# A change to a kernel

A Trainium2 kernel in raw Bass. Each change is traced through the code before it is run; then its result is given, and at the end why.

## The inputs

From the reference program:

~~~python
D_MODEL = 1024
BATCH = 1
SEQ = 128
DEPTH = 1
DEC_BATCH = 1
DEC_SEQ = 512
PAST_LEN = 256
GRID_W = 64
D_ATTN = D_MODEL // 2
HEAD_DIM = 64
N_HEADS_A = D_ATTN // HEAD_DIM
WIN_ROWS = 8
WIN_COLS = 16
D_POOL = D_MODEL // 4
POOL_WINDOWS = (2, 4, 8, 16)
POOL_GROUP_DIM = D_POOL // len(POOL_WINDOWS)
D_CONV = D_MODEL // 4
CONV_WIDTH = 31
D_MIX = D_ATTN + D_POOL + D_CONV
D_IN = 3 * D_ATTN + D_POOL + 2 * D_CONV
N_EXPERTS = 16
N_GROUPS = 4
EXPERTS_PER_GROUP = N_EXPERTS // N_GROUPS
TOP_K = 2
D_FF = 512
EPS = 1e-6
kernel_name = "hybrid_natten_pool_conformer_moe_diffusion_step"
_drawn_inputs = setup_inputs
def setup_inputs(seed: int = 0) -> dict:
    key = jax.random.key(seed)
    ks = jax.random.split(key, 32)
    def nrm(k, shape, s):
        return jax.random.normal(k, shape, jnp.float32) * s
    return {
        "x_prompt": nrm(ks[0], (BATCH, SEQ, D_MODEL), 1.0),
        "x_sample": nrm(ks[1], (DEC_BATCH, DEC_SEQ, D_MODEL), 1.0),
        "cache_k": nrm(ks[2], (DEC_BATCH, DEPTH, PAST_LEN, N_HEADS_A, HEAD_DIM), 1.0),
        "cache_v": nrm(ks[3], (DEC_BATCH, DEPTH, PAST_LEN, N_HEADS_A, HEAD_DIM), 1.0),
        "c": nrm(ks[4], (DEC_BATCH, D_MODEL), 1.0),
        "c_ctx": nrm(ks[5], (D_MODEL,), 1.0),
        "w_ada": nrm(ks[6], (DEPTH, D_MODEL, 6 * D_MODEL), 0.5 * D_MODEL ** -0.5),
        "b_ada": nrm(ks[7], (DEPTH, 6 * D_MODEL), 0.02),
        "norm1_g": 1.0 + nrm(ks[8], (DEPTH, D_MODEL), 0.1),
        "norm2_g": 1.0 + nrm(ks[9], (DEPTH, D_MODEL), 0.1),
        "w_in": nrm(ks[10], (DEPTH, D_MODEL, D_IN), D_MODEL ** -0.5),
        "w_out": nrm(ks[11], (DEPTH, D_MIX, D_MODEL), D_MIX ** -0.5),
        "rpb": nrm(ks[12], (DEPTH, N_HEADS_A, 2 * WIN_ROWS - 1, 2 * WIN_COLS - 1), 0.1),
        "pool_w": nrm(ks[13], (DEPTH, len(POOL_WINDOWS), POOL_GROUP_DIM, POOL_GROUP_DIM), POOL_GROUP_DIM ** -0.5),
        "pool_scale": 1.0 + nrm(ks[14], (DEPTH, D_POOL), 0.1),
        "conv_w": nrm(ks[15], (DEPTH, CONV_WIDTH, D_CONV), CONV_WIDTH ** -0.5),
        "conv_b": nrm(ks[16], (DEPTH, D_CONV), 0.02),
        "conv_ln_g": 1.0 + nrm(ks[17], (DEPTH, D_CONV), 0.1),
        "conv_ln_b": nrm(ks[18], (DEPTH, D_CONV), 0.02),
        "conv_pw_w": nrm(ks[19], (DEPTH, D_CONV, D_CONV), D_CONV ** -0.5),
        "conv_pw_b": nrm(ks[20], (DEPTH, D_CONV), 0.02),
        "w_router": nrm(ks[21], (D_MODEL, N_EXPERTS), D_MODEL ** -0.5),
        "b_router": nrm(ks[22], (N_EXPERTS,), 0.01),
        "moe_w_gate": nrm(ks[23], (DEPTH, N_EXPERTS, D_MODEL, D_FF), D_MODEL ** -0.5),
        "moe_w_up": nrm(ks[24], (DEPTH, N_EXPERTS, D_MODEL, D_FF), D_MODEL ** -0.5),
        "moe_w_down": nrm(ks[25], (DEPTH, N_EXPERTS, D_FF, D_MODEL), D_FF ** -0.5),
        "final_g": 1.0 + nrm(ks[26], (D_MODEL,), 0.1),
    }
def setup_inputs(seed=0):
    import zlib
    import numpy as np
    out = dict(_drawn_inputs(seed))
    spreads = {}
    factors = {'cache_k': 3.01,
     'rpb': 8.0,
     'pool_scale': 2.688,
     'conv_b': 6.061,
     'conv_ln_g': 2.879,
     'conv_ln_b': 6.258,
     'conv_pw_b': 8.0}
    for name, (base, spread) in spreads.items():
        noise = np.random.default_rng([zlib.crc32(name.encode()), seed]).standard_normal(out[name].shape)
        drawn = base * np.exp(spread * noise) if base else spread * noise
        out[name] = __import__('jax').numpy.asarray(drawn.astype(out[name].dtype))
    for name, factor in factors.items():
        out[name] = (out[name] * factor).astype(out[name].dtype)
    return out
~~~

## The kernel

This version passes the check below. Parts that the changes do not touch are left out, as marked.

~~~python
from contextlib import ExitStack
import numpy as np
import concourse.bass as bass
from concourse import mybir
from concourse.alu_op_type import AluOpType as ALU
ACT = mybir.ActivationFunctionType
F32 = mybir.dt.float32
U32 = mybir.dt.uint32
I32 = mybir.dt.int32
AX = mybir.AxisListType
P = 128
D = 1024
KD = D // P
NCTX = 128
NLAT = 512
NTOK = NLAT + NCTX
TT = NTOK // P
ROWS, COLS = 8, 64
G, GC = 8, 8
H, DH = 8, 64
DA = H * DH
PAST = 256
WR, WC = 8, 16
NE, NG, EPG = 16, 4, 4
DFF = 512
FC = DFF // P
TAPS = 31
HALO = TAPS // 2
EPS = 1e-6
NEG = -1e30
PADP = 8
LP = NLAT + 2 * PADP + NCTX + 2 * PADP
LC = NLAT + 2 * HALO + NCTX + 2 * HALO
CTXP = NLAT + 2 * PADP
CTXC = NLAT + 2 * HALO
NACC = LC - 2 * HALO
CAP = [P] * 6 + [96] * 6 + [64] * 4
EXTRA = 32
WIDE = 2
VISIT = [0, 1, 12, 2, 6, 7, 13, 3, 8, 9, 14, 4, 10, 11, 15, 5]
def most_overflow():
    left, n = 2 * NTOK, 0
    for least in sorted(c + 1 + EXTRA * (p == WIDE) for p, c in enumerate(CAP)) + [P] * (2 * NTOK // P):
        if left < least:
            return n
        left, n = left - least, n + 1
MAXOV = most_overflow()
MAXOV += MAXOV % 2
NT = NE + MAXOV + 2
# ... lines 50 to 56 stand in the diff
CO, _o = {}, 0
for _n, _w in CW:
    CO[_n] = (_o, _o + _w)
    _o += _w
CWID = _o
VR = [("c_ctx", 8), ("c", 8), ("norm1_g", 8), ("b_ada", 48)]
VR2 = [("norm2_g", 8), ("pool_scale", 2), ("conv_b", 2), ("conv_ln_g", 2), ("conv_ln_b", 2), ("conv_pw_b", 2)]
VO, _o = {}, 0
for _n, _w in VR:
    VO[_n] = (_o, _w)
    _o += _w
NVEC = _o
_o = 2 * TAPS
for _n, _w in VR2:
    VO[_n] = (_o, _w)
    _o += _w
NCW = _o
def shape_constants():
    c = np.zeros((P, CWID), np.float32)
    def put(name, v):
        c[:, CO[name][0]:CO[name][1]] = v
    p = np.arange(P)
    put("ident", np.eye(P))
    put("tri", p[:, None] < p[None, :])
    put("ones", 1.0)
    put("iota", p[None, :])
    put("tok", p[:, None] + P * np.arange(TT)[None, :])
    put("tie", (np.arange(4)[None, :] < np.arange(4)[:, None]).reshape(1, 16))
    e = np.ones((P, 2, 2, 8))
    w_of = np.array([[2, 4], [8, 16]])
    for ch in range(2):
        for half in range(2):
            w = w_of[ch, half]
            for i in range(8):
                e[64 * half:64 * half + 64, ch, 0, i] = w / min(w, i + w // 2)
                e[64 * half:64 * half + 64, ch, 1, i] = w / min(w, 8 - i + w // 2)
    put("edge", e.reshape(P, 32))
    put("invw", 1.0 / w_of.T[p // 64])
    put("cols2", 0.0)
    put("fold", p[:, None] % 32 == np.arange(16)[None, :])
    put("thr", P * np.arange(8)[None, :])
    gq, qc = p // 64, p % 64 // 8
    k = np.arange(256)
    gk, kc = k // 64, k % 64 // 8
    m = np.zeros((P, 3, 256))
    for v, t in enumerate((0, 1, 3)):
        qcol = (2 * t + gq) * 8 + qc
        kcol = (2 * t - 1 + gk) * 8 + kc
        cs = np.clip(qcol - WC // 2, 0, COLS - WC)
        ok = (kcol[None] >= cs[:, None]) & (kcol[None] < cs[:, None] + WC) & (kcol[None] >= 0) & (kcol[None] < COLS)
        m[:, v] = np.where(ok, 0.0, NEG)
    put("mask", m.reshape(P, 768))
    return c
def fill_plan(evacuation):
    plan = [(("vec",), "D")]
    turned = [(("xT", i, h), "AD"[h]) for i in range(TT) for h in range(2)]
    plan += turned[0:6] + [(("ada", 0), "A")] + turned[6:] + [(("adT", 0), "A"), (("ada", 2), "A"), (("adT", 2), "A")]
    plan += [(("cw",), "D")]
    for j in (1, 3):
        plan += [(("ada", j), "A"), (("adT", j), "A")]
    plan += [(("pa", m), "A") for m in range(4)] + [(("pac",), "A"), (("ada", 4), "A")]
    plan += [(("g", m), "A") for m in range(2)] + [(("gc",), "A"), (("adT", 4), "A"), (("ada", 5), "A")]
    plan += [(("q", m), "A") for m in range(4)] + [(("qc",), "A"), (("adT", 5), "A"), (("ada", 6), "A")]
    plan += [(("ck", i), "A") for i in range(2)]
    plan += [(("k", m), "A") for m in range(4)] + [(("kc",), "A"), (("adT", 6), "A"), (("ada", 7), "A")]
    plan += [(("mu",), "D"), (("muc",), "D")]
    plan += [(("v", m), "A") for m in range(2)] + [(("var",), "D"), (("varc",), "D")]
    plan += [(("v", m), "A") for m in range(2, 4)] + [(("vc",), "A"), (("adT", 7), "A"), (("ada", 8), "A")]
    plan += [(("ko",), "A"), (("pl", 0), "A"), (("pl", 1), "A"), (("plc",), "A"), (("adT", 8), "A")]
    for j in range(STEPS):
        scores = [(("S", 2 * j + u), "A") for u in range(2) if j < PAIRS]
        turned = [(("PT", 2 * j - 2 + u), "A") for u in range(2) if 1 <= j < PAIRS + 1]
        others = [(key, "D" if key[0] in ("Sc", "wo") else "A") for key in BESIDE.get(j, ())]
        plan += turned + scores + others if evacuation or j >= PAIRS else scores + turned + others
        if j >= 5 and j % 4 == 1:
            plan.append((("R", j // 4 - 1), "D"))
    plan += [(("PTc", 0), "A"), (("PTc", 1), "A"), (("wo", 0, 1), "D"), (("wo", 1, 0), "D"), (("aT", 4), "A")]
    for i in range(1, TT + LAG):
        if 1 < i < TT:
            plan.append((("wo", i, 0), "D"))
# ... lines 137 to 174 left out
def build(nc, t):
# ... lines 176 to 180 left out
    bank = [ctx.enter_context(nc.psum_tensor(f"bank{i}", [P, 512], F32)) for i in range(8)]
# ... lines 182 to 188 left out
    vecT = sb("vecT", [P, NVEC])
    cwT = sb("cwT", [P, NCW])
    cond = sb("cond", [P, KD, 32])
    adr = sb("adr", [P, P])
    mod = sb("mod", [P, 6, 2, KD])
    poolw = sb("poolw", [P, 2, P])
    pww = sb("pww", [P, 2, 256])
    wrb = sb("wrb", [P, (KD + 1) * NE])
    st = sb("st", [P, 3, 32])
    ss = sb("ss", [P, 3, TT])
    ridx = sb("ridx", [P, NT], U32)
    gi = sb("gi", [P, 2], U32)
    slot_u = sb("slot_u", [P, 2, TT], U32)
    wts = sb("wts", [P, 2, TT])
    oi = sb("oi", [P, 36], I32)
    wr = wrb[:, 0:KD * NE].rearrange("p (k n) -> p k n", k=KD)
    br = wrb[:, KD * NE:]
    def K(name):
        return cst[:, CO[name][0]:CO[name][1]]
    def V(name):
        return (vecT if name in dict(VR) else cwT)[:, VO[name][0]:VO[name][0] + VO[name][1]]
    ident = K("ident")
    hT = ra[:, :].rearrange("p (k n) -> p k n", k=KD)
    bc = ra[:, 0:4096].rearrange("p (b n) -> p b n", b=4)
    cuts, o = [], 0
    for n in (4 * NTOK, 4 * 640, 4 * PAST, 4 * NCTX, 4 * 520, 520, 2 * 520, 512, H * 256, 1024, 2048, 1024):
        cuts.append(rb[:, o:o + n])
        o += n
    assert o <= 16984
    qT, kT, kcT, kpT = (v.rearrange("p (m n) -> p m n", m=4) for v in cuts[0:4])
    vl = cuts[4].rearrange("p (j h e) -> p j h e", j=4, h=H)
    vp = cuts[5].rearrange("p (h e) -> p h e", h=H)
    vc = cuts[6].rearrange("p (j h e) -> p j h e", j=2, h=H)
    at = cuts[7]
    raw = cuts[8].rearrange("p (h r w) -> p h r w", h=H, r=8)
    bm = cuts[9].rearrange("p (b n) -> p b n", b=4)
    pr = cuts[10].rearrange("p (b n) -> p b n", b=4)
    pts = cuts[11].rearrange("p (b n) -> p b n", b=2)
    hT0 = cuts[9].rearrange("p (k n) -> p k n", k=KD)
    ckr = cuts[10][:, 0:1024].rearrange("p (j n) -> p j n", j=2)
    odd = rb[:, 0:12288].rearrange("p (q n) -> p q n", q=3)
    bc2 = rb[:, 12288:14336].rearrange("p (b n) -> p b n", b=2)
    h2 = rb[:, 14336:16384].rearrange("p (b n) -> p b n", b=2)
    rowhot = rb[:, 12288:12288 + 10 * P].rearrange("p (b n) -> p b n", b=10)
    tilehot = rb[:, 13568:13568 + 10 * NT].rearrange("p (b n) -> p b n", b=10)
    firsthot = rb[:, 14100:14110].rearrange("p (a e) -> p a e", e=2)
    before = rb[:, 13568 + 10 * NT:13568 + 10 * NT + (TT + 1) * NE]
    up, s1, s2 = (rc[:, i * 2 * LP:(i + 1) * 2 * LP].rearrange("p (m n) -> p m n", m=2) for i in range(3))
    mT = rc[:, :].rearrange("p (k n) -> p k n", k=KD)
    xn = re[:, 0:2048].rearrange("p (b n) -> p b n", b=2)
    junk = re[:, 2048:3072]
    junk2 = ra[:, 4096:5120]
    e0, e1, e2, e3 = 2 * LC, 2 * LC + 2 * NTOK, 2 * LC + 2 * NTOK + 2 * NACC, 2 * LC + 4 * NTOK + 2 * NACC
    yc = re[:, 0:e0].rearrange("p (m n) -> p m n", m=2)
    sg = re[:, e0:e1].rearrange("p (m n) -> p m n", m=2)
    acc = re[:, e1:e2].rearrange("p (m n) -> p m n", m=2)
    df = re[:, e2:e3].rearrange("p (m n) -> p m n", m=2)
    rs = re[:, 0:NTOK]
    mrow = re[0:48, 5312:5440]
    vrow, cwrow, rprow = re[:, 5000:5128], re[:, 5128:5256], re[:, 5256:5304]
    h2T = re[:, 0:5120].rearrange("p (k n) -> p k n", k=KD)
    xg = rc[:, 0:2048].rearrange("p (b n) -> p b n", b=2)
    xt = rc[:, 2048:4096].rearrange("p (b k n) -> p b k n", b=2, k=KD)
    hid = rc[:, 4096:5120].rearrange("p (b n) -> p b n", b=2)
    yo = re[:, 0:2048].rearrange("p (b n) -> p b n", b=2)
    gs = re[:, 2048:3072].rearrange("p (b n) -> p b n", b=2)
    hidT = re[:, 3072:4096].rearrange("p (b n) -> p b n", b=2)
    wset = [[slots[:, s, :] for s in EVEN], [odd[:, q, :] for q in range(3)]]
    fy = slots[:, :, :].rearrange("p a b -> p (a b)")[:, 0:2 * TT * D].rearrange("p (c k n) -> p c k n", c=TT, k=2)
    xg2 = ra[0:EXTRA, 3072:4096]
    xt2 = ra[:, 4096:4352].rearrange("p (k n) -> p k n", k=KD)
    gs2, hid2, hidT2, yo2 = ra[:, 4352:4480], ra[:, 4480:4608], ra[:, 4608:4736], ra[:, 4736:4992]
    diag = rb[:, 14336:14336 + 2 * TT * P].rearrange("p (k c n) -> p k c n", k=2, c=TT)
    picked = rb[:, 15616:15616 + NTOK]
    ylast = ra[:, 3072:4096]
    pa_, pb_ = ra[:, 4096:4416], ra[:, 4416:4736]
    rw = re[:, 5120:5440]
    S = {n: sem(n) for n in """cst_in rest_in w3_in vec_in cw_in small_in poolw_in cachek_in cachev_in rpb_in rpad_out rwin_out raw_in bc_in bc2_in
        psum_full evac_a evac_d cond_zero cond_ready ssq_ready ms_ready sqrt_ready xn_ready mod_ready h_ready h0_ready
        pads_ready rpad_ready ones_ready tap_done df_ready sq_ready sd_ready yn_ready
# ... lines 269 to 275 stand in the diff
    w_odd = [sem(f"w_odd{i}") for i in range(3)]
    x_in = [sem(f"x_in{i}") for i in range(TT)]
    h2_out = [sem(f"h2_out{i}") for i in range(2)]
    xg_in = [sem(f"xg_in{i}") for i in range(2)]
    y_out = [sem(f"y_out{i}") for i in range(2)]
    fy_in = [sem(f"fy_in{i}") for i in range(TT)]
    def chained(eng, name):
        n = [0]
        def link(ins):
            n[0] += 1
            ins.then_inc(S[name], 1)
            eng.wait_ge(S[name], n[0])
        return link
    def filled(eng, *key):
        eng.wait_ge(S["psum_full"], NTH[key] + 1)
        return bank[BANK[key]]
    def emptied(eng, *key):
        eng.wait_ge(S["evac_a" if WHO[key] == "A" else "evac_d"], TURN[key])
    def group(ap):
        return ap.rearrange("p (r g c) -> p g c r", r=ROWS, g=G)
    def ungroup(ap):
        return ap.rearrange("p (g c r) -> p g c r", r=ROWS, g=G)
    def by_columns(ap, i):
        return ap.rearrange("p k (s r) -> p k r s", r=ROWS)[:, :, 2 * i:2 * i + 2]
    def by_rows(ap, i):
        return ap.rearrange("p m (r i c) -> p i m c r", r=ROWS, i=TT - 1)[:, i]
    def ge(eng, s, n):
        if not (isinstance(n, int) and n <= 0):
            eng.wait_ge(S[s] if isinstance(s, str) else s, n)
    def over_tiles(eng, body, over_body=None):
        for n in range(NE):
            if n == NE - 1:
                eng.wait_ge(S["oi_ready"], 1)
                more = eng.value_load(oi[0:1, 0:1], min_val=0, max_val=MAXOV)
            body(n // 2, n % 2)
        with eng.If(more > 0):
            (over_body or body)(NE // 2, 0)
            with eng.If(more > 1):
                (over_body or body)(NE // 2, 1)
            with eng.If(more > 2):
                with eng.Fori(NE // 2 + 1, NE // 2 + MAXOV // 2) as i:
                    for b in range(2):
                        with eng.If(more > i * 2 + (b - NE)):
                            (over_body or body)(i, b)
                    eng.nop()
    def turn(i, b):
        return 2 * i + b if isinstance(i, int) else NE
    def place(n):
        return VISIT[n] if n < NE else n
    def cap(n):
        return CAP[VISIT[n]] if n < NE else P
    def pieces(n):
        return 0 if n == NE - 1 else {P: 1, 96: 6, 64: 2}[cap(n)]
    def stored(b, n):
        return 16 * sum(pieces(m) for m in range(b, min(n, NE), 2))
    def y_stored(i, b):
        if isinstance(i, int):
            return stored(b, 2 * i + b) + 16 * max(0, i - NE // 2)
        return i * 16 + (stored(b, NE) - 16 * (NE // 2))
    block = ctx.enter_context(nc.Block())
    @block.sync
    def _(sp):
        sp.dma_start(cst[:, 0:P], t["consts"][:, 0:P]).then_inc(S["cst_in"], 16)
        for n, (key, _) in enumerate(LOADS):
            for i in range(TT) if n == 0 else ():
                if i < 4:
                    sp.dma_start(x[:, i, :], t["x_sample"][0, i * P:(i + 1) * P]).then_inc(x_in[i], 16)
                else:
                    sp.dma_start(x[:, 4, :], t["x_prompt"][0]).then_inc(x_in[4], 16)
            if n == 3:
                sp.dma_start(cst[:, P:], t["consts"][:, P:]).then_inc(S["rest_in"], 16)
            if n == 6:
                sp.dma_start(pww[:, :, :], t["conv_pw_w"][0].rearrange("(k p) n -> p k n", p=P)).then_inc(S["small_in"], 16)
                sp.dma_start(wr, t["w_router"].rearrange("(k p) n -> p k n", p=P)).then_inc(S["small_in"], 16)
                sp.dma_start(br, t["b_router"].rearrange("(a n) -> a n", a=1).to_broadcast([P, NE])).then_inc(S["small_in"], 16)
            if n == 7:
                sp.dma_start(ckr[:, :, :], t["cache_k"][0, 0].rearrange("(j p) h e -> p j (h e)", p=P)).then_inc(S["cachek_in"], 16)
                for j in range(2):
                    sp.dma_start(vc[:, j, :, 0:DH], t["cache_v"][0, 0, j * P:(j + 1) * P]).then_inc(S["cachev_in"], 16)
            if BEFORE[n] is not None:
# ... lines 356 to 400 left out
        def store(b, tile):
            sp.wait_ge(S["y_evac_a"], tile + 1)
            sp.wait_ge(S["y_evac_d"], tile + 1)
# ... lines 404 to 465 left out
        for c in range(TT):
            sp.wait_ge(S["out_ready"], c + 1)
            if c < 4:
                sp.dma_start(t["y_sample"][0, c * P:(c + 1) * P], fy[:, c, 1, :]).then_inc(S["out_done"], 16)
            else:
                sp.dma_start(t["y_prompt"][0], fy[:, c, 1, :]).then_inc(S["out_done"], 16)
        sp.wait_ge(S["out_done"], 16 * TT)
    @block.scalar
    def _(act):
        link = chained(act, "act_chain")
# ... lines 476 to 646 left out
        def h2_out_of_psum(i):
            for hf in range(2):
                b = filled(act, "hT", i, hf)
                evac(h2T[:, 4 * hf:4 * hf + 4, i * P:(i + 1) * P], b[:, :].rearrange("p (k n) -> p k n", k=4))
# ... lines 651 to 677 left out
        def tiles(i, b):
# ... lines 679 to 693 left out
            if turn(i, b) == 1:
                act.wait_ge(S["sel_full"], 1)
                sc.activation(picked[:, 0:512], bank[4][:, :], ACT.Copy).then_inc(S["sel_evac_a"], 1)
# ... lines 697 to 703 left out
            if turn(i, b) == NE - 1:
                sc.activation(ylast[:, 0:512], bank[4][:, :], ACT.Copy).then_inc(S["y_evac_a"], 1)
                act.wait_ge(S["y_full"], 2 * NE)
                sc.activation(ylast[:, 512:D], bank[5][:, :], ACT.Copy).then_inc(S["y_evac_d"], 1)
            else:
                sc.activation(yo[:, b, 0:w], bank[4][:, 0:w], ACT.Copy).then_inc(S["y_evac_a"], 1)
# ... lines 710 to 717 left out
        for d in range(TT):
            act.wait_ge(S["x2_ready"], d + 1)
            sc.activation(fy[:, d, 1, :], x[:, d, :], ACT.Square, accum_out=ss[:, 0, d:d + 1]).then_inc(S["ssq3_ready"], 1)
            act.wait_ge(S["ms3_ready"], d + 1)
            sc.activation(ss[:, 1, d:d + 1], ss[:, 0, d:d + 1], ACT.Sqrt).then_inc(S["sqrt3_ready"], 1)
    @block.vector
    def _(dve):
        link = chained(dve, "dve_chain")
# ... lines 726 to 811 left out
            emptied(dve, "S", 8 * tile + 7)
# ... lines 813 to 836 left out
        def add_mixed(i, hf):
            if (i, hf) == (0, 0):
                dve.wait_ge(S["bc_in"], 16 * 4)
            b = filled(dve, "wo", i, hf)
            cols = slice(512 * hf, 512 * hf + 512)
            link(v.tensor_tensor(b[:, :], b[:, :], bc[:, 0 if i < 4 else 1, cols], ALU.mult))
            v.tensor_tensor(x[:, i, cols], x[:, i, cols], b[:, :], ALU.add).then_inc(S["evac_d"], 1)
# ... lines 844 to 859 left out
        for i in range(TT):
# ... lines 861 to 877 left out
            ins = v.scalar_tensor_tensor(h2[:, i % 2, :], x[:, i, :], ss[:, 2, i:i + 1],
                                         bc[:, 2, :] if i < 4 else bc2[:, 0, :], ALU.mult, ALU.mult)
# ... lines 880 to 1024 left out
        link(v.tensor_tensor(tv, jj, row16(off), ALU.is_ge))
        link(v.tensor_tensor(tu, jj, row16(upto), ALU.is_lt))
        link(v.tensor_tensor(tv, tv, tu, ALU.mult))
        link(v.tensor_tensor(tv, tv, row16(K("iota")[:, 0:NE]), ALU.mult))
        link(v.tensor_reduce(names[:, 1:1 + MAXOV], tv, AX.X, ALU.add))
        link(v.tensor_tensor(pairs, K("iota")[:, 2:NE].unsqueeze(2).to_broadcast([P, 14, 14]),
                             base[:, 2:NE].unsqueeze(1).to_broadcast([P, 14, 14]), ALU.is_equal))
        link(v.tensor_tensor(pairs, pairs, K("iota")[:, 2:NE].unsqueeze(1).to_broadcast([P, 14, 14]), ALU.mult))
        link(v.tensor_reduce(names[:, 1 + MAXOV:], pairs, AX.X, ALU.add))
        v.tensor_copy(oi[:, 0:1 + MAXOV + 14], names).then_inc(S["oi_ready"], 1)
        pf = ra[:, 4096:4160].rearrange("p (b n) -> p b n", b=2)
        for k in range(2):
            link(v.tensor_tensor(tmp, aff, hot[:, k], ALU.mult))
            link(v.tensor_reduce(wts[:, k, :], three(tmp), AX.X, ALU.add))
        link(v.tensor_tensor(pf[:, 1, 0:TT], wts[:, 0, :], wts[:, 1, :], ALU.add))
        link(v.reciprocal(pf[:, 1, 8:8 + TT], pf[:, 1, 0:TT]))
        for k in range(2):
            link(v.tensor_tensor(wts[:, k, :], wts[:, k, :], pf[:, 1, 8:8 + TT], ALU.mult))
        for b in range(2):
            dve.wait_ge(h2_out[b], 16 * (3 - b))
        v.tensor_tensor(diag, ident.unsqueeze(1).unsqueeze(1).to_broadcast([P, 2, TT, P]),
                        wts[:, :, :].unsqueeze(3).to_broadcast([P, 2, TT, P]), ALU.mult).then_inc(S["diag_ready"], 1)
        b = filled(dve, "table")
        evac(ridx[:, 2:NT], b[:, 2:NT])
        def xt_out(i, b):
            c = cap(turn(i, b))
            dve.wait_ge(S["xt_full"], i * 4 + (2 * b + 2))
            ge(dve, "gu_full", i * 4 + (2 * b - 2))
            v.tensor_copy(xt[:, b, 4:8, 0:c],
                          bank[1][:, :].rearrange("p (k n) -> p k n", k=4)[:, :, 0:c]).then_inc(S["xt_evac_d"], 1)
        def selection():
            mine = ov
            link(v.tensor_scalar(mine, til, float(VISIT[-1]), None, ALU.is_equal))
            link(v.tensor_tensor(mine, mine, wts[:, :, :], ALU.mult))
            hots = rowhot.rearrange("p (k i) n -> p k i n", k=2)
            link(v.tensor_tensor(hots, hots, mine.unsqueeze(3).to_broadcast([P, 2, TT, P]), ALU.mult))
            v.tensor_tensor(hots[:, 0], hots[:, 0], hots[:, 1], ALU.add).then_inc(S["sel_ready"], 1)
        def tiles(i, b):
            c = cap(turn(i, b))
            dve.wait_ge(S["silu_done"], i * 2 + (b + 1))
            dve.wait_ge(S["gu_full"], i * 4 + (2 * b + 2))
            ge(dve, "hidT_full", i * 4 + (2 * b - 2))
            for cols in {P: (slice(0, 256), slice(256, 512)), 96: (slice(0, 256), slice(256, 384)),
                         64: (slice(0, 128), slice(128, 256))}[c]:
                v.tensor_tensor(hid[:, b, cols], gs[:, b, cols], bank[3][:, cols], ALU.mult).then_inc(S["hid_done"], 1)
            if turn(i, b) == WTILE:
                dve.wait_ge(S["more_silu"], 1)
                v.tensor_tensor(hid2, gs2, bank[1][:, 0:P], ALU.mult).then_inc(S["more_hid"], 1)
            if turn(i, b) == 1:
                dve.wait_ge(S["sel_full"], 1)
                v.tensor_copy(picked[:, 512:NTOK], bank[5][:, 0:P]).then_inc(S["sel_evac_d"], 1)
            dve.wait_ge(S["hidT_full"], i * 4 + (2 * b + 2))
            ge(dve, "y_full", i * 4 + (2 * b - 2))
            a, w = {P: (256, 256), 96: (256, 128), 64: (128, 128)}[c]
            v.tensor_copy(hidT[:, b, a:a + w], bank[7][:, 0:w]).then_inc(S["hidT_evac_d"], 1)
            if turn(i, b) == WTILE:
                v.tensor_copy(hidT2, bank[7][:, 256:384]).then_inc(S["more_hidT_evac"], 1)
            xt_out(i + b, 1 - b)
            if turn(i, b) == 0:
                selection()
            if turn(i, b) == NE - 1:
                return
            dve.wait_ge(S["y_full"], i * 4 + (2 * b + 2))
            ge(dve, y_out[b], y_stored(i, b))
            a, w = (256, 256) if c == 64 else (512, 256 if c == 96 else 512)
            v.tensor_copy(yo[:, b, a:a + w], bank[5][:, 0:w]).then_inc(S["y_evac_d"], 1)
        over_tiles(dve, tiles)
        def mean_square(c):
            dve.wait_ge(S["ssq3_ready"], c + 1)
            v.tensor_scalar(ss[:, 0, c:c + 1], ss[:, 0, c:c + 1], 1.0 / D, EPS, ALU.mult, ALU.add).then_inc(S["ms3_ready"], 1)
        def inverse(c):
            dve.wait_ge(S["sqrt3_ready"], c + 1)
            v.reciprocal(ss[:, 2, c:c + 1], ss[:, 1, c:c + 1]).then_inc(S["rms3_ready"], 1)
        def finished(c):
            dve.wait_ge(S["rms3_ready"], c + 1)
            v.scalar_tensor_tensor(fy[:, c, 1, :], x[:, c, :], ss[:, 2, c:c + 1], bc[:, 2, :],
                                   ALU.mult, ALU.mult).then_inc(S["out_ready"], 1)
        dve.wait_ge(S["bcend_in"], 16 * 3)
        for c in range(FIRST):
            dve.wait_ge(fy_in[c], 32)
# ... lines 1105 to 1117 stand in the diff
            if c >= 1:
                inverse(c - 1)
                finished(c - 1)
        mean_square(TT - 1)
        inverse(TT - 1)
        finished(TT - 1)
    @block.gpsimd
    def _(pool):
        link = chained(pool, "pool_chain")
        g = nc.gpsimd
        g.memset(cond[:, :, :], 0.0).then_inc(S["cond_zero"], 1)
        link(g.memset(rprow[0:120, :], 0.0))
        pool.dma_start(rprow[0:120, 0:31], t["rpb"][0].rearrange("h a b -> (h a) b")).then_inc(S["rpb_in"], 16)
        pool.dma_start(cwrow[0:2 * TAPS, :], t["conv_w"][0].rearrange("k (m p) -> (k m) p", p=P)).then_inc(S["cw_in"], 16)
        for name, rows in VR2:
            src = t[name]
            if len(src.shape) == 2:
                src = src[0]
            o = VO[name][0]
            pool.dma_start(cwrow[o:o + rows, :], src.rearrange("(a p) -> a p", p=P)).then_inc(S["cw_in"], 16)
        g.memset(poolw[:, :, :], 0.0).then_inc(S["rpad_ready"], 1)
        g.memset(vp[:, :, DH:DH + 1], 1.0).then_inc(S["ones_ready"], 1)
        g.memset(rc[:, 0:2 * LP], 0.0).then_inc(S["pads_ready"], 1)
        g.memset(cuts[11], 0.0).then_inc(S["zeros_ready"], 1)
        pool.wait_ge(S["rpad_ready"], 1)
        for q in range(4):
            a, m = 64 * (q % 2), q // 2
            pool.dma_start(poolw[a:a + 64, m, a:a + 64], t["pool_w"][0, q]).then_inc(S["poolw_in"], 16)
        pool.wait_ge(S["rpb_in"], 16)
        pool.dma_start(t["rpad"], rprow[0:120, :]).then_inc(S["rpad_out"], 16)
        filled(pool, "xT", TT - 1, 1)
        g.memset(re[:, 0:e0], 0.0).then_inc(S["pads_ready"], 1)
        def modulation(vec, a=0, n=KD):
            emptied(pool, "adT", 2 * vec + (a + n) // 4 - 1)
            m = mod[:, vec, :, a:a + n]
            def both(rows):
                return rows.unsqueeze(1).to_broadcast([P, 2, n])
            ins = g.tensor_tensor(m, m, both(V("b_ada")[:, 8 * vec + a:8 * vec + a + n]), ALU.add)
            if vec in (1, 4):
                link(ins)
                link(g.tensor_scalar(m, m, 1.0, None, ALU.add))
                ins = g.tensor_tensor(m, m, both(V("norm1_g" if vec == 1 else "norm2_g")[:, a:a + n]), ALU.mult)
            ins.then_inc(S["mod_ready"], 1)
        pool.wait_ge(S["evac_d"], 1)
        for a in (0, 4):
            modulation(0, a, 4)
            modulation(1, a, 4)
        pool.wait_ge(S["h_ready"], KD)
        g.tensor_copy(hT0[:, :, 0:64], hT[:, :, NLAT - 64:NLAT])
        g.tensor_copy(hT0[:, :, 64:128], hT[:, :, 0:64]).then_inc(S["h0_ready"], 1)
        pool.wait_ge(S["rpad_out"], 16)
        rp = t["rpad"].rearrange("(h a) w -> h a w", h=H)
        flat = t["rwin"].rearrange("q h a w -> (q h a w)")
        pool.wait_ge(S["zeros_ready"], 1)
        pool.dma_start(flat[0:8].unsqueeze(0), cuts[11][0:1, 0:8]).then_inc(S["rwin_out"], 16)
        pool.dma_start(flat[8 + 16384:24576].rearrange("(a b) -> a b", a=8), cuts[11][0:8, 0:1023]).then_inc(S["rwin_out"], 16)
        for qr in range(ROWS):
            pool.dma_start(flat[8 + 2048 * qr:8 + 2048 * qr + 2048].rearrange("(h a w) -> h a w", h=H, a=8),
                           rp[:, 7 - qr:15 - qr, 0:32]).then_inc(S["rwin_out"], 16)
        pool.wait_ge(S["rwin_out"], 16 * (ROWS + 2))
        for gq in range(2):
            for qc in range(GC):
                a = 15 - 8 * gq - qc
                pool.dma_start(cuts[8][64 * gq + 8 * qc:64 * gq + 8 * qc + 8, :],
                               flat[a:a + 16384].rearrange("(q n) -> q n", q=ROWS)).then_inc(S["raw_in"], 16)
        emptied(pool, "pac")
        seg = ((PADP, 0, NLAT), (CTXP + PADP, NLAT, NCTX))
        def mean(src, m, half):
            p = slice(64 * half, 64 * half + 64)
            for a, b, w in seg:
                link(g.tensor_scalar(df[p, m, b:b + w], src[p, m, a:a + w], K("invw")[p, m:m + 1], None, ALU.mult))
        pool.wait_ge(S["rest_in"], 16)
        link(g.tensor_tensor(s1[:, :, 1:LP], up[:, :, 0:LP - 1], up[:, :, 1:LP], ALU.add))
        mean(s1, 0, 0)
        link(g.tensor_tensor(s2[:, :, 2:LP - 1], s1[:, :, 1:LP - 2], s1[:, :, 3:LP], ALU.add))
        mean(s2, 0, 1)
        link(g.tensor_tensor(s1[:, :, 4:LP - 3], s2[:, :, 2:LP - 5], s2[:, :, 6:LP - 1], ALU.add))
        mean(s1, 1, 0)
        link(g.tensor_tensor(s2[:, :, 8:LP - 7], s1[:, :, 4:LP - 11], s1[:, :, 12:LP - 3], ALU.add))
        mean(s2, 1, 1)
# ... lines 1198 to 1227 left out
        for q, (vec, who) in enumerate(((0, 1), (0, 0), (2, 1), (1, 1))):
            pool.dma_start(bc[:, q, :], row(vec, who)).then_inc(S["bc_in"], 16)
# ... lines 1230 to 1232 left out
        for i in range(TT):
            if i < TT - 1:
                pool.wait_ge(S["hn_ready"], i + 1)
                g.tensor_tensor(h2[:, i % 2, :], h2[:, i % 2, :], bc[:, 3, :], ALU.add).then_inc(S["h2_ready"], 1)
# ... lines 1237 to 1240 left out
        def gate_rows():
# ... lines 1242 to 1244 left out
            for q, src in enumerate((row(3, 1), row(3, 0), t["final_g"].rearrange("(a n) -> a n", a=1).to_broadcast([P, D]))):
                pool.dma_start(bc[:, q, :], src).then_inc(S["bcend_in"], 16)
# ... lines 1247 to 1279 left out
        for c in range(TT):
            for k in range(2):
                g.indirect_dma_start(fy[:, c, k, :], None, t["yd"],
# ... lines 1283 to 1285 left out
    def _(pe):
# ... lines 1287 to 1318 left out
        def keep_warm(n):
            for _ in range(n):
                mm(bank[7][:, 0:P], ident, ident, start=True, stop=True)
# ... lines 1322 to 1325 left out
        for i in range(TT):
            pe.wait_ge(S["xn_ready"], i + 1)
            for hf in range(2):
                transposes(("xT", i, hf), [xn[:, i % 2, (4 * hf + q) * P:(4 * hf + q + 1) * P] for q in range(4)])
# ... lines 1330 to 1355 left out
        keep_warm(10)
# ... lines 1357 to 1445 left out
        def project_out(i, hf):
            if not wo:
                wo.extend(slot("out", j).rearrange("p (k n) -> p k n", k=4) for j in range(2))
            b = take("wo", i, hf)
            for k in (4, 5, 6, 7, 0, 1, 2, 3):
                if (i, hf, k) == (0, 0, 0):
                    pe.wait_ge(S["mixed_ready"], 4)
                if (i, hf, k) == (4, 0, 0):
                    emptied(pe, "aT", 4)
                ins = mm(b[:, :], mT[:, k, i * P:(i + 1) * P], wo[k // 4][:, k % 4, 512 * hf:512 * hf + 512],
# ... lines 1456 to 1535 left out
        for i in range(1, TT + LAG):
# ... lines 1537 to 1539 left out
            if c >= 0:
# ... lines 1541 to 1544 left out
                for hf in range(2):
                    transposes(("hT", c, hf), [h2[:, c % 2, (4 * hf + q) * P:(4 * hf + q + 1) * P] for q in range(4)])
            if i < TT:
                project_out(i, 1)
            if i >= TT:
                keep_warm(6)
# ... lines 1551 to 1554 left out
        for j in (10, 11):
            ada(j)
            keep_warm(2)
# ... lines 1558 to 1566 left out
        keep_warm(4)
# ... lines 1568 to 1574 left out
        keep_warm(12)
# ... lines 1576 to 1584 left out
        def xT(i, b, hf):
            if hf == 0:
# ... lines 1587 to 1590 left out
            for q in range(4):
                ins = nc.tensor.transpose(bank[hf][:, q * P:q * P + c], xg[0:c, b, 4 * hf + q:D:KD], ident[0:c, 0:c])
# ... lines 1593 to 1615 left out
        def down_rows(hf, wd, ht, lead):
            for f in range(FC):
                if lead and f == 2:
                    lead()
                ins = mm(bank[4 + hf][:, :], ht[:, f * P:(f + 1) * P], wd[:, f, 512 * hf:512 * hf + 512],
                         start=f == 0, stop=f == FC - 1)
            return ins
        def down_halves(to, wd, ht, a, w):
            for n, f in enumerate((0, 2, 1, 3)):
                for h in range(2):
                    o = f % 2 * P + f // 2 * 64
                    ins = mm(to[64 * h:64 * h + 64, 0:w], ht[:, o:o + 64], wd[:, f, 512 * h + a:512 * h + a + w],
                             start=n == 0, stop=n == FC - 1)
            return ins
        def down_quarters(to, wd, ht):
            for f in range(FC):
                for h in range(4):
                    ins = mm(to[32 * h:32 * h + 32, 0:256], ht[:, 256 + 32 * f:288 + 32 * f], wd[:, f, 256 * h:256 * h + 256],
# ... lines 1634 to 1647 left out
        def tiles(i, b):
# ... lines 1649 to 1657 left out
                    ins = nc.tensor.transpose(bank[0][:, EXTRA * q:EXTRA * q + EXTRA], xg2[:, q:D:KD],
                                              ident[0:EXTRA, 0:EXTRA])
                ins.then_inc(S["more_xt"], 1)
            ge(pe, "hid_done", i * 4 + 2 * b)
            if c == P:
                ins = gate_up_rows(0, w, rows)
                if wide:
                    pe.wait_ge(S["more_xt_evac"], 1)
                    ins = gate_up_more(0, w)
                ins.then_inc(S["gu_full"], 1)
                w = weights(i, b, 1)
                ins = gate_up_rows(1, w, rows)
                if wide:
                    ins = gate_up_more(1, w)
                ins.then_inc(S["gu_full"], 1)
            elif c == 96:
                gate_up_halves(0, w, rows)
                gate_up_quarters(0, w, rows).then_inc(S["gu_full"], 1)
                w = weights(i, b, 1)
                gate_up_quarters(1, w, rows)
                gate_up_halves(1, w, rows).then_inc(S["gu_full"], 1)
            else:
                gate_up_halves(0, w, rows).then_inc(S["gu_full"], 1)
                w = weights(i, b, 1)
                gate_up_halves(1, w, rows).then_inc(S["gu_full"], 1)
            if turn(i, b) == 0:
                table()
                b_ = take("gateT")
                pe.wait_ge(S["mod_ready"], 8)
                give(nc.tensor.transpose(b_[0:16, 0:P], mod[:, 5, :, :].rearrange("p s k -> p (s k)"), ident))
            if wide:
                pe.wait_ge(S["more_silu"], 1)
            xT(i + b, 1 - b, 0)
            if turn(i, b) == 1:
                pe.wait_ge(S["sel_ready"], 1)
                pe.wait_ge(S["y_evac_a"], 1)
                pe.wait_ge(S["y_evac_d"], 1)
                for q in range(4):
                    nc.tensor.transpose(bank[4][:, q * P:(q + 1) * P], rowhot[:, q, :], ident)
                nc.tensor.transpose(bank[5][:, 0:P], rowhot[:, 4, :], ident).then_inc(S["sel_full"], 1)
            if turn(i, b) == WTILE + 1:
                pe.wait_ge(S["more_y_evac"], 1)
            ge(pe, "hidT_evac_a", i * 2 + b)
            ge(pe, "hidT_evac_d", i * 2 + b)
            for hf in range(2):
                pe.wait_ge(S["hid_done"], i * 4 + (2 * b + hf + 1))
                for n, f in enumerate({P: ((0, 1), (2, 3)), 96: ((0, 1), (2,)), 64: ((0,), (1,))}[c][hf]):
                    ins = nc.tensor.transpose(bank[6 + hf][:, n * P:(n + 1) * P], hid[:, b, f * P:(f + 1) * P], ident)
                if wide and hf == 1:
                    pe.wait_ge(S["more_hid"], 1)
                    ins = nc.tensor.transpose(bank[7][:, 256:384], hid2, ident)
                ins.then_inc(S["hidT_full"], 1)
            xT(i + b, 1 - b, 1)
            wd = weights(i, b, 2)
            if turn(i, b) == 0:
                emptied(pe, "table")
                emptied(pe, "gateT")
            if turn(i, b) == 1:
                pe.wait_ge(S["sel_evac_a"], 1)
                pe.wait_ge(S["sel_evac_d"], 1)
            ht = hidT[:, b, :]
            ge(pe, "y_evac_a", i * 2 + b)
            ge(pe, "y_evac_d", i * 2 + b)
            pe.wait_ge(S["hidT_evac_a"], i * 2 + (b + 1))
            if c == P:
                down_rows(0, wd, ht, lambda: pe.wait_ge(S["hidT_evac_d"], i * 2 + (b + 1))).then_inc(S["y_full"], 1)
                if wide:
                    pe.wait_ge(S["more_hidT_evac"], 1)
                    down_more(wd).then_inc(S["more_y"], 1)
                down_rows(1, wd, ht, None).then_inc(S["y_full"], 1)
            elif c == 96:
                down_halves(bank[4], wd, ht, 0, 512).then_inc(S["y_full"], 1)
                pe.wait_ge(S["hidT_evac_d"], i * 2 + (b + 1))
                down_quarters(bank[5], wd, ht).then_inc(S["y_full"], 1)
            else:
                pe.wait_ge(S["hidT_evac_d"], i * 2 + (b + 1))
                down_halves(bank[4], wd, ht, 0, 256).then_inc(S["y_full"], 1)
                down_halves(bank[5], wd, ht, 256, 256).then_inc(S["y_full"], 1)
        for hf in range(2):
            xT(0, 0, hf)
# ... lines 1738 to 1754 stand in the diff
                    pe.wait_ge(S["y_evac_d" if hf else "y_evac_a"], NE)
                mm(to[:, :], picked[:, c * P:(c + 1) * P], ylast[:, cols], start=c < FIRST, stop=True).then_inc(S["sum_ready"], 1)
    ctx.close()
_INS = ["x_prompt", "x_sample", "cache_k", "cache_v", "c", "c_ctx", "w_ada", "b_ada", "norm1_g", "norm2_g", "w_in",
        "w_out", "rpb", "pool_w", "pool_scale", "conv_w", "conv_b", "conv_ln_g", "conv_ln_b", "conv_pw_w",
        "conv_pw_b", "w_router", "b_router", "moe_w_gate", "moe_w_up", "moe_w_down", "final_g"]
_OUTS = [("y_prompt", (1, NCTX, D)), ("y_sample", (1, NLAT, D)), ("new_k", (1, 1, NCTX, H, DH)),
         ("new_v", (1, 1, NCTX, H, DH))]
_SCRATCH = [("h2d", (NTOK, D)), ("yd", (BIG * P, D)), ("modr", (64, P)), ("rpad", (120, 48)), ("rwin", (8, H, 8, 48))]
def kernel(**inputs):
    import numpy as _np
    import concourse.bacc as _bacc
    from concourse.bass_utils import run_bass_kernel_spmd as _run
    nc = _bacc.Bacc("TRN2", target_bir_lowering=False, num_devices=1)
    arrays, t = {}, {}
    for name in _INS + ["consts"]:
        a = shape_constants() if name == "consts" else _np.ascontiguousarray(inputs[name])
        arrays[f"in_{name}"] = a
        t[name] = nc.dram_tensor(f"in_{name}", a.shape, F32, kind="ExternalInput").ap()
    for name, shape in _OUTS:
        t[name] = nc.dram_tensor(f"out_{name}", shape, F32, kind="ExternalOutput").ap()
    for name, shape in _SCRATCH:
        t[name] = nc.dram_tensor(f"scratch_{name}", shape, F32, kind="Internal").ap()
    build(nc, t)
    r = _run(nc, [arrays], core_ids=[0])
    return tuple(r.results[0][f"out_{name}"] for name, _ in _OUTS)
~~~

## The check

Each version is built for the chip and then run in the instruction-level simulator with its race detector on. The run must end, and the outputs must be finite and agree with the reference within bounds. A version can fail by a data race, a semaphore race, a deadlock, NaN or inf, wrong values, a read of memory that it has not written, or a refusal by the build. The simulator fills memory that was never written with NaN and refuses most reads of bytes that still belong to an earlier tile.

## Change 1, to the kernel above

~~~diff
--- before.py
+++ after.py
@@ -50,7 +50,7 @@
 MORE = NE + MAXOV
 BIG = MORE + 1
 WTILE = VISIT.index(WIDE)
-FIRST = 2
+FIRST = 0
 RING = 6
 CW = [("ident", P), ("tri", P), ("ones", P), ("iota", P), ("tok", TT), ("tie", 16),
       ("edge", 32), ("invw", 2), ("cols2", 2), ("mask", 3 * 256), ("thr", 8), ("fold", 16)]
@@ -269,7 +269,7 @@
         act_ready bm_ready smax_done pv_done spread_ready mixed_ready o_free expc_done mrow_out kcache_out vcache_out
         ssq2_ready ms2_ready sqrt2_ready hn_ready h2_ready h2_last tiles_hot rows_hot route_ready ridx_ready oi_ready
         xt_full xt_evac_a xt_evac_d gu_full silu_done hid_done hidT_full hidT_evac_a hidT_evac_d y_full y_evac_a y_evac_d bcend_in
-        ahead_ready sel_ready sel_full sel_evac_a sel_evac_d diag_ready sum_ready x2_ready ssq3_ready ms3_ready sqrt3_ready rms3_ready out_ready out_done
+        sel_ready sel_full sel_evac_a sel_evac_d diag_ready sum_ready x2_ready ssq3_ready ms3_ready sqrt3_ready rms3_ready out_ready out_done
         more_in more_xt more_xt_evac more_silu more_hid more_hidT_evac more_y more_y_evac more_out
         zeros_ready zeros_out moe_stored over_stored gi_seen xg_seen gi_ready dve_chain pool_chain act_chain""".split()}
     w_slot = [sem(f"w_slot{i}") for i in range(3)]
@@ -1105,13 +1105,12 @@
             link(v.tensor_scalar(fy[:, c, 1, :], fy[:, c, 1, :], wts[:, 1, c:c + 1], None, ALU.mult))
             link(v.scalar_tensor_tensor(fy[:, c, 0, :], fy[:, c, 0, :], wts[:, 0, c:c + 1], fy[:, c, 1, :], ALU.mult, ALU.add))
             link(v.tensor_tensor(fy[:, c, 0, :], fy[:, c, 0, :], bc[:, 0, :], ALU.mult))
-            v.tensor_tensor(x[:, c, :], x[:, c, :], fy[:, c, 0, :], ALU.add).then_inc(S["ahead_ready"], 1)
-            dve.wait_ge(S["ahead_ready"], c + 1)
+            link(v.tensor_tensor(x[:, c, :], x[:, c, :], fy[:, c, 0, :], ALU.add))
         for c in range(TT):
             for hf in range(2):
                 dve.wait_ge(S["sum_ready"], 2 * c + hf + 1)
                 cols = slice(512 * hf, 512 * hf + 512)
-                link(v.tensor_tensor(fy[:, c, 0, cols], bank[(2, 6, 0, 4)[c % 4] + hf][:, :], bc[:, 0 if c < 4 else 1, cols], ALU.mult))
+                link(v.tensor_tensor(fy[:, c, 0, cols], bank[(2, 6, 4, 2, 6)[c] + hf][:, :], bc[:, 0 if c < 4 else 1, cols], ALU.mult))
             if c >= 1:
                 mean_square(c - 1)
             v.tensor_tensor(x[:, c, :], x[:, c, :], fy[:, c, 0, :], ALU.add).then_inc(S["x2_ready"], 1)
@@ -1738,17 +1737,17 @@
         keep_warm(4)
         over_tiles(pe, tiles)
         pe.wait_ge(S["diag_ready"], 1)
-        keep_warm(4)
         for c in range(TT):
             if c >= FIRST:
                 pe.wait_ge(fy_in[c], 32)
+            if c >= 3:
+                pe.wait_ge(S["x2_ready"], c - 2)
             if c == 2:
-                pe.wait_ge(S["ahead_ready"], 1)
-            if c >= 4:
-                pe.wait_ge(S["x2_ready"], c - 3)
+                pe.wait_ge(S["y_evac_a"], NE)
+                pe.wait_ge(S["y_evac_d"], NE)
             for hf in range(2):
                 cols = slice(512 * hf, 512 * hf + 512)
-                to = bank[(2, 6, 0, 4)[c % 4] + hf]
+                to = bank[(2, 6, 4, 2, 6)[c] + hf]
                 for q in range(2) if c >= FIRST else ():
                     mm(to[:, :], diag[:, q, c, :], fy[:, c, q, cols], start=q == 0, stop=False)
                 if c == 0:
~~~

### Trace

**Step 1. The diff, hunk by hunk.**
- `FIRST = 2` becomes `FIRST = 0`. It sets the DVE pre-loop `for c in range(FIRST)`, the PE tests `c >= FIRST`, and `start=c < FIRST` on the final matmul.
- `ahead_ready` leaves the semaphore list.
- DVE pre-loop: the last add becomes a `link`, and the inc and wait on `ahead_ready` go. DVE main loop: the bank tuple `(2, 6, 0, 4)[c % 4]` becomes `(2, 6, 4, 2, 6)[c]`.
- PE tail: `keep_warm(4)` after `diag_ready` goes (bank 7). The wait on `x2_ready` is now for c >= 3 with value c - 2. At c == 2 the wait on `ahead_ready` becomes two waits for NE on `y_evac_a` and `y_evac_d`. The bank tuple changes in the same way.

**Step 2. Trips of the loops.** On DVE `range(0)` is empty, so nothing there scales `fy` or adds into `x` any more. On PE every c in 0..4 now takes `wait_ge(fy_in[c], 32)`. For each half it then runs q = 0 with start=True and q = 1 with start=False, both with stop=False. The `picked`/`ylast` matmul follows with `start=c < FIRST`, which is False, and stop=True. Bank pairs: c=0 uses 2,3; c=1 uses 6,7; c=2 uses 4,5; c=3 uses 2,3; c=4 uses 6,7. The tuple has five entries and TT is 640/128 = 5, so indexing is legal. PE and DVE use the same tuple.

**Step 3. Is the sum counted once and fully?** Before, tokens of c = 0, 1 got w0·y0 + w1·y1 on DVE, times `bc[:, 0]`, and the picked part was added by the main loop. Now `diag[:, q, c, :]` times `fy[:, c, q, cols]` gives both weighted rows in PSUM, the picked part accumulates, and `bc[:, 0 if c < 4 else 1, cols]` multiplies the total. These are the same terms, each once. `diag` is written for all `[P, 2, TT, P]`, so c = 0 and 1 exist: 2·5·128 = 1280 elements at 14336..15616, next to `picked` at 15616..16256, with no overlap. PE waits `diag_ready`. `wts` is already normalised by the two link-ordered multiplies before `diag` is written.

**Step 4. Do the accumulation flags hold?** The PSUM page of the Trainium skill says a first matmul clears the bits over the bank and the written quadrants, and later matmuls then add. Each output covers 128 partitions by 512 fp32, one whole bank. The q = 0 matmul opens it and no other matmul touches that bank before stop. `start=False` on the picked matmul would be wrong without a q = 0 matmul before it, but `c >= FIRST` is always true now. The flags close.

**Step 5. First use of banks 2,3 at c = 0.** Could a gate/up reader still be busy? DVE reads `bank[3]` into `hid` after `silu_done`, so SiLU has finished with its bank too. In every tile, overflow tiles included, PE waits `hid_done` up to `i*4 + (2*b + hf + 1)` for both halves before the hidT transposes. The readers are therefore done before PE leaves `over_tiles`.

**Step 6. Banks 6,7 at c = 1.** These hold hidT. The tile body waits `hidT_evac_a` at `i*2 + (b + 1)` and `hidT_evac_d` at the same value (through the lambda when c == P) before the down matmuls end. The last tile, plain or overflow, is covered. Removing `keep_warm(4)` removes writes to bank 7 and carries no wait with it.

**Step 7. Banks 4,5 at c = 2, the riskiest place.** Tile NE - 1 leaves bank 4 through ACT into `ylast[:, 0:512]` (`y_evac_a`) and bank 5 through ACT into `ylast[:, 512:D]` (`y_evac_d`), each reaching 16. The waits for NE cover that case, and the printed waits under `if c == 0:` already made PE see 16 on both.

With overflow tiles the counts go past 16. Does NE then let PE write while the overflow evacuation reads bank 4? NE alone would. PE has also passed `fy_in[0]`, `fy_in[1]` and `fy_in[2]`. Those gathers read `yd`, which holds the overflow tiles' rows, and `store` on sync waits `y_evac_a` and `y_evac_d` at `tile + 1` before it moves a tile. The gather's own waits stand in lines left out. The gathers of every c draw on the same `yd`, and the kernel before also reached banks 4,5 (at c = 3) behind `fy_in` with the same NE waits. No printed line of the diff weakens this order.

**Step 8. Two engines increment `y_evac_d`. Is the wait for NE a semaphore race?** ACT makes increment 16 in tile 15 and DVE returns early there. DVE makes increment 17 only after `y_full` of tile 16. PE issues that tile's down matmuls after `y_evac_d >= 16`, so the increments are ordered and the sixteenth is always ACT's.

**Step 9. Reuse of the banks.** At c = 3 PE waits `x2_ready >= 1`. DVE increments it after both bank reads of c = 0, and each read sits in a `link` that waits for its completion. So banks 2,3 are free. At c = 4, `x2_ready >= 2` covers banks 6,7 the same way. At c = 2 the banks are not a reuse by this loop.

**Step 10. Hazards on `fy`, with the DVE wait on `fy_in` gone.** DVE writes `fy[:, c, 0, 0:512]` after `sum_ready >= 2c+1`. PE has then read those columns, having waited for 32 on `fy_in[c]`, which is both gathers of 16. The second half of PE reads columns 512..1023, which are disjoint. ACT's Square writes `fy[:, d, 1, :]` after `x2_ready >= d+1`, behind `sum_ready >= 2d+2`, so PE's reads of k = 1 are over. For c = 0, 1 these PE reads are new, and the chain is the one just given.

**Step 11. Deadlock.** PE now stops at `fy_in[0]` with all tiles issued. The stores need evacuations by ACT and DVE, which need PE work already issued and earlier stores (`y_out[b]`). DVE stands at `bcend_in` (48) and then at `sum_ready`. At c = 3 PE needs `x2_ready` 1, which needs `sum_ready` 2, given at c = 0. There is no printed cycle. Whether Pool's left-out waits before the gathers name any tail semaphore cannot be seen, but the diff does not touch them.

**Step 12. Names and legality.** All printed uses of `ahead_ready` (two on DVE, one on PE) are gone. New operands are fp32 SBUF for PE. DVE takes one PSUM input, `bank[...]`, with `bc` in SBUF, which the PSUM page allows.

**Step 13. Weighing.** No fault was found. The riskiest access is the write of banks 4,5 at c = 2 after overflow tiles, closed by `pe.wait_ge(fy_in[c], 32)` together with the `tile + 1` waits of `store`, and by the NE waits for `ylast`. The remaining doubt lies in the left-out gather lines. The version should pass.

Verdict before the run: it passes the check (chance of passing: 90 in 100).

### Result

The version passed the check.

## Why change 1 passed

A near version failed with a data race:

~~~text
PsumBankConflict: PSUM bank conflict (core 0): DVE READ(bank2) and the earlier PE WRITE(bank2) both use PSUM bank 2, partitions 0-31, and nothing orders them: the earlier instruction is PE instruction #2697 and engine DVE is only synchronized with PE instructions through #2691.
Prior Instruction I-6776 :  PE Matmult out=[dt.float32@bank2_set:[[512, 128], [1, 512]]] in=[dt.float32@ra_set+3072:[[5120, 128], [1, 512]], dt.float32@rb_set+16128:[[16984, 128], [1, 128]]] start_tensor_calc=False stop_tensor_calc=True tile_size=(128, 128) tile_position=(0, 0)  update:S[sum_ready]++1
[cut]
~~~

From that version to this one:

~~~diff
--- before.py
+++ after.py
@@ -1111,5 +1111,5 @@
                 dve.wait_ge(S["sum_ready"], 2 * c + hf + 1)
                 cols = slice(512 * hf, 512 * hf + 512)
-                link(v.tensor_tensor(fy[:, c, 0, cols], bank[(2, 6, 4, 2)[c % 4] + hf][:, :], bc[:, 0 if c < 4 else 1, cols], ALU.mult))
+                link(v.tensor_tensor(fy[:, c, 0, cols], bank[(2, 6, 4, 2, 6)[c] + hf][:, :], bc[:, 0 if c < 4 else 1, cols], ALU.mult))
             if c >= 1:
                 mean_square(c - 1)
@@ -1742,5 +1742,5 @@
                 pe.wait_ge(fy_in[c], 32)
             if c >= 3:
-                pe.wait_ge(S["x2_ready"], (1, 1)[c - 3])
+                pe.wait_ge(S["x2_ready"], c - 2)
             if c == 2:
                 pe.wait_ge(S["y_evac_a"], NE)
@@ -1748,5 +1748,5 @@
             for hf in range(2):
                 cols = slice(512 * hf, 512 * hf + 512)
-                to = bank[(2, 6, 4, 2)[c % 4] + hf]
+                to = bank[(2, 6, 4, 2, 6)[c] + hf]
                 for q in range(2) if c >= FIRST else ():
                     mm(to[:, :], diag[:, q, c, :], fy[:, c, q, cols], start=q == 0, stop=False)
~~~

The easiest place to break is bank reuse at the end of the tail. Five token tiles share three pairs, `(2, 6, 4, 2, 6)[c]`, so c = 3 takes banks 2,3 from c = 0 and c = 4 takes banks 6,7 from c = 1. `pe.wait_ge(S["x2_ready"], c - 2)` gives 1 and 2. DVE raises `x2_ready` for a tile only after both linked reads of its banks, so the old readers are done.

The near version had `(2, 6, 4, 2)[c % 4]`, which sends c = 4 to index 0, bank 2, the pair c = 3 had just filled, and its wait was only `(1, 1)[c - 3]`, value 1. The message confirms the PE side: the matmul reads `rb_set+16128`, and `picked` starts at 15616, so the offset is 512, c = 4; `ra_set+3072` is the first half of `ylast`. The DVE read is likely that of c = 3, half 0: DVE is synchronized through #2691, two groups of three matmuls before #2697.

The deciding rule, from the PSUM skill page and the message, is that two engines must not use one bank and quadrant unordered; on the chip, if the two do so at the same time, that is an error, not a stall. The `FIRST = 0` accumulation holds because q = 0 opens each bank with `start=q == 0`.

The trace in hindsight. Step 9 decided it: it pairs c = 3 with `x2_ready >= 1` and c = 4 with `x2_ready >= 2`. The near version had the first of these; at c = 4 it lacked a wait that covers the previous reader of the banks it wrote. Step 2 had the bank pairs right. Step 13 put the greatest risk at banks 4,5 for c = 2; the near run shows a fault where c = 4 reuses the banks of c = 3 instead.

Steps 7 and 11 leaned on left-out gather and store lines. The pass settles those for the run made; whether that run took overflow tiles is not shown, so the overflow order stays open.

To carry over. When a rotation of PSUM bank pairs is shortened, list the bank of every trip including the last, and check that the writer's wait reaches the count raised after the previous reader of that same bank.
